# A change to a kernel

A Trainium2 kernel in raw Bass. Each change is traced through the code before it is run; then its result is given, and at the end why.

## The inputs

From the reference program:

~~~python
D_MODEL = 1024
BATCH = 1
SEQ = 256
DEPTH = 2
N_MIXERS = 4
N_CONV = (DEPTH + 3) // N_MIXERS
N_SGU = (DEPTH + 2) // N_MIXERS
N_GDN = (DEPTH + 1) // N_MIXERS
N_MLA = DEPTH // N_MIXERS
N_DENSE = (DEPTH + 1) // 2
N_MOE = DEPTH // 2
DEEPNORM_ALPHA = (2 * DEPTH) ** 0.25
DEEPNORM_BETA = (8 * DEPTH) ** -0.25
CONV_WIDTH = 31
SGU_CHUNK = 128
SGU_GROUPS = 8
SGU_HALF = 2 * D_MODEL
GDN_HEADS = 8
GDN_DK = 128
GDN_DV = 128
GDN_CONV = 4
GDN_CHUNK = 64
GDN_QKV = 2 * GDN_HEADS * GDN_DK + GDN_HEADS * GDN_DV
GDN_PROJ = GDN_QKV + GDN_HEADS * GDN_DV + 2 * GDN_HEADS
MLA_HEADS = 8
MLA_Q_RANK = 512
MLA_KV_RANK = 256
MLA_NOPE = 128
MLA_ROPE = 64
MLA_V = 128
ROPE_THETA = 10000.0
Q_BLOCK = 128
FFN_HIDDEN = 7 * D_MODEL // 2
N_EXPERTS = 8
TOP_K = 2
MOE_BLOCK = 256
kernel_name = "hybrid_conv_sgu_gdn_mla_moe_deepnorm_adaln"
~~~

The reference program's inputs, by name, type and shape:

~~~text
x: float32 [1, 256, 1024]
c: float32 [1, 1024]
positions: int32 [1, 256]
ada_w: float32 [2, 1024, 6144]
ada_b: float32 [2, 6144]
ln_g: float32 [2, 2, 1024]
ln_b: float32 [2, 2, 1024]
conv_w_in: float32 [1, 1024, 2048]
conv_dw: float32 [1, 31, 1024]
conv_dw_b: float32 [1, 1024]
conv_ln_g: float32 [1, 1024]
conv_ln_b: float32 [1, 1024]
conv_w_out: float32 [1, 1024, 1024]
sgu_w_in: float32 [1, 1024, 4096]
sgu_b_in: float32 [1, 4096]
sgu_ln_g: float32 [1, 2048]
sgu_ln_b: float32 [1, 2048]
sgu_w_s: float32 [1, 8, 128, 128]
sgu_b_s: float32 [1, 8, 128]
sgu_w_out: float32 [1, 2048, 1024]
gdn_w_in: float32 [0, 1024, 4112]
gdn_conv: float32 [0, 4, 3072]
gdn_a_log: float32 [0, 8]
gdn_dt_bias: float32 [0, 8]
gdn_norm_g: float32 [0, 128]
gdn_w_out: float32 [0, 1024, 1024]
mla_w_in: float32 [0, 1024, 832]
mla_q_norm_g: float32 [0, 512]
mla_kv_norm_g: float32 [0, 256]
mla_w_uq: float32 [0, 512, 1536]
mla_w_ukv: float32 [0, 256, 2048]
mla_w_out: float32 [0, 1024, 1024]
ffn_w_in: float32 [1, 1024, 7168]
ffn_w_out: float32 [1, 3584, 1024]
moe_router: float32 [1, 1024, 8]
moe_w_in: float32 [1, 8, 1024, 7168]
moe_w_out: float32 [1, 8, 3584, 1024]
~~~

## The kernel

This version passes the check below. Parts that the changes do not touch are left out, as marked.

~~~python
from contextlib import ExitStack
import concourse.bass as bass
from concourse import mybir
ALU = mybir.AluOpType
ACT = mybir.ActivationFunctionType
F32 = mybir.dt.float32
F32R = mybir.dt.float32r
I32 = mybir.dt.int32
U32 = mybir.dt.uint32
P = 128
BANK = 512
SLOTS = 7
UNIT = 2048
HALF = UNIT // 2
def hybrid_trunk(nc, x, c, ada_w, ada_b, ln_g, ln_b, conv_w_in, conv_dw, conv_dw_b, conv_ln_g,
                 conv_ln_b, conv_w_out, sgu_w_in, sgu_b_in, sgu_ln_g, sgu_ln_b, sgu_w_s, sgu_b_s,
                 sgu_w_out, ffn_w_in, ffn_w_out, moe_router, moe_w_in, moe_w_out, out):
    _, S, D = x.shape
    NT = S // P
    KC = D // P
    F = ffn_w_out.shape[1]
    NJ = F // BANK
    FC = F // P
    E = moe_router.shape[2]
    TAPS = conv_dw.shape[1]
    PADL = TAPS - 1
    HS = sgu_w_out.shape[1]
    HC = HS // P
    G = sgu_w_s.shape[1]
    GW = HS // G
    DEPTH = ada_w.shape[0]
    ALPHA = (2 * DEPTH) ** 0.25
    SEG = 6
    ADB = SEG * D // BANK
    XS = 32
    CAP = P + XS
    NCOL = E + 4
# ... lines 38 to 45 stand in the diff
        return w.rearrange("(k p) n -> p k n", p=P)[:, 4 * kh:4 * kh + 4, col:col + BANK]
    def out_unit(w, m):
        return w.rearrange("(k p) n -> p k n", p=P)[:, 2 * m:2 * m + 2, :]
    units, ada_at, split_at = [], [], []
    def add_ada(layer, b):
        for kh in range(2):
            ada_at.append(len(units))
            units.append(("ada", len(ada_at) - 1, in_unit(ada_w[layer], b * BANK, kh)))
    def add_split(ap):
        split_at.append(len(units))
        units.append(("split", len(split_at) - 1, ap))
    for b in range(4):
        add_ada(0, b)
    for blk in range(2):
        for col in (D, 0):
            for kh in range(2):
# ... lines 62 to 85 left out
    with ExitStack() as ctx:
        def sem(name):
            return ctx.enter_context(nc.semaphore(name))
# ... lines 89 to 98 left out
        ident = sb("ident", [P, P])
# ... lines 100 to 103 left out
        vcols = sb("vcols", [P, P])
# ... lines 105 to 110 left out
        wsT = sb("wsT", [P, G, P])
        bsT = sb("bsT", [P, G])
# ... lines 113 to 118 left out
        ps = ctx.enter_context(nc.psum_tensor("ps", [P, 8, BANK], F32))
        ARENA = 80
        sb("arena", [P, ARENA * 256])
        base = nc.sbuf_base - ARENA * 1024
        def at(kib, name, shape, dt=F32):
            return nc.alloc_sbuf_tensor_at(name, shape, dt, offset=int(base + kib * 1024))
        hT_hi = at(0, "hT_hi", [P, KC, S], F32R)
        hT_lo = at(8, "hT_lo", [P, KC, S], F32R)
        ztmp_early = at(8, "ztmp_early", [P, NT, D])
        ztmp_late = at(24, "ztmp_late", [P, NT, D])
        h32 = at(16, "h32", [P, KC, S])
        ypad = at(24, "ypad", [P, KC, PADL + S])
        ycv = at(34, "ycv", [P, KC, S])
        ysq = at(42, "ysq", [P, KC, S])
        y_hi = at(50, "y_hi", [P, KC, S], F32R)
        y_lo = at(58, "y_lo", [P, KC, S], F32R)
        sig = at(66, "sig", [P, 4, S])
# ... lines 136 to 141 stand in the diff
        dwrow = at(43, "dwrow", [TAPS, D])
        bsrow = at(47, "bsrow", [G, P])
        wsr = at(50, "wsr", [P, G, P])
        wsm = at(54, "wsm", [P, G, P])
        f_sil = at(16, "f_sil", [P, NT, BANK])
        f_hid = at(20, "f_hid", [P, NT, BANK])
        hid_hi = at(24, "hid_hi", [P, FC, S], F32R)
        hid_lo = at(52, "hid_lo", [P, FC, S], F32R)
        vv = at(24, "vv", [P, NT, HS])
        uu = at(40, "uu", [P, NT, HS])
        s_lng = at(56, "s_lng", [P, HS])
        s_lnb = at(64, "s_lnb", [P, HS])
        brow = at(72, "brow", [P, 2, BANK])
        uT_hi = at(0, "uT_hi", [P, HC, S], F32R)
        uT_lo = at(56, "uT_lo", [P, HC, S], F32R)
# ... lines 157 to 175 left out
        def small(name, cols, dt=F32):
            t = nc.alloc_sbuf_tensor_at(name, [P, *cols], dt, offset=base + small_at[0])
# ... lines 178 to 197 left out
        before = small("before", [E])
# ... lines 199 to 203 left out
        meta = small("meta", [XF + 1 + NCOL])
        metai = small("metai", [XF + 1 + NCOL], I32)
        landed = [sem(f"landed{i}") for i in range(SLOTS)]
        x_landed, vec_landed, misc_landed = sem("x_landed"), sem("vec_landed"), sem("misc_landed")
        rows_landed, gb_landed = sem("rows_landed"), sem("gb_landed")
        sln_landed = sem("sln_landed")
        brow_landed = [sem("brow_landed0"), sem("brow_landed1")]
        stored = sem("stored")
        lo_seen = sem("lo_seen")
        consts, pool_step, ws_masked = sem("consts"), sem("pool_step"), sem("ws_masked")
        hi_ready, lo_ready, half_used = sem("hi_ready"), sem("lo_ready"), sem("half_used")
        ada_used, ada_copied, ada_sums, ada_out = sem("ada_used"), sem("ada_copied"), sem("ada_sums"), sem("ada_out")
        vec_ps, vec_out, ws_ps, ws_out = sem("vec_ps"), sem("vec_out"), sem("ws_ps"), sem("ws_out")
        csil_ready, modb_ready, iota_ready = sem("csil_ready"), sem("modb_ready"), sem("iota_ready")
        pad_zero = sem("pad_zero")
# ... lines 219 to 224 stand in the diff
        y_done, ab_ready, rows_used = sem("y_done"), sem("ab_ready"), sem("rows_used")
        silu_out, hid_out, hidT_ps, hidT_hi, hidT_lo = (
            sem(n) for n in ("silu_out", "hid_out", "hidT_ps", "hidT_hi", "hidT_lo"))
        zb_out, gelu_out, vvar, vdev, v_normed, v_scaled, v_ready, sv_ps, gated, uT_ps, uT_hi_out, \
            uT_lo_out = (
            sem(n) for n in ("zb_out", "gelu_out", "vvar", "vdev", "v_normed", "v_scaled", "v_ready", "sv_ps", "gated", "uT_ps",
                             "uT_hi_out", "uT_lo_out"))
        logit_ps, mdif, mgate, mask_ready, rank_ps, meta_ready = (
            sem(n) for n in ("logit_ps", "mdif", "mgate", "mask_ready", "rank_ps", "meta_ready"))
        oneh_out, pick_ready, picked_ps, xe32_out, xe_hi_out, xe_ready = (
            sem(n) for n in ("oneh_out", "pick_ready", "picked_ps", "xe32_out", "xe_hi_out",
                             "xe_ready"))
        ggT_ps, ggT_out, ye_ready, spread_ps, acc_out = (
            sem(n) for n in ("ggT_ps", "ggT_out", "ye_ready", "spread_ps", "acc_out"))
        dve_step, dve_turn, dve_last = sem("dve_step"), sem("dve_turn"), sem("dve_last")
# ... lines 240 to 251 left out
        def _(sp):
# ... lines 253 to 257 left out
            for pos, (kind, n, src) in enumerate(units):
# ... lines 259 to 264 left out
                dst = ring[:, pos % SLOTS, :].rearrange("p (k n) -> p k n", k=src.shape[1])
                sp.dma_start(dst, src).then_inc(landed[pos % SLOTS], 16)
# ... lines 267 to 270 left out
            def expert(e, i, wholly):
                for u in range(FFU):
                    h = 2 * (MOE + u - SLOTS) + 2
                    if wholly is None:
                        sp.wait_ge(half_used, i * (2 * FFU) + h)
                    else:
                        sp.wait_ge(lo_ready, i * (2 * FFU) + h)
                        sp.sem_inc(lo_seen, 1)
                        sp.wait_ge(half_used, (i * (2 * FFU) + wholly[u >= SLOTS]) + (h - 4))
# ... lines 280 to 286 left out
                    dst = ring[:, u % SLOTS, :].rearrange("p (k n) -> p k n", k=k)
                    sp.dma_start(dst, src).then_inc(landed[u % SLOTS], 16)
# ... lines 289 to 298 left out
                    e = sp.value_load(metai[0:1, bass.ds(i - E, 1)], min_val=0, max_val=E - 1)
                    expert(e, i, freed(i))
                sp.nop()
            for t in range(NT):
                sp.wait_ge(x_ready, 2 * 3 + t + 1)
                sp.dma_start(out[0, tok(t), :], xs[:, t, :]).then_inc(stored, 16)
            sp.wait_ge(stored, 16 * NT)
        @block.gpsimd
        def _(pool):
            pool.memset(ident[:, :], 0.0).then_inc(pool_step, 1)
            pool.memset(ones[:, :], 1.0).then_inc(pool_step, 1)
            pool.memset(tri[:, :], 0.0).then_inc(pool_step, 1)
            pool.memset(sel4[:, :], 0.0).then_inc(pool_step, 1)
            pool.iota(iota_i[:, :], pattern=[[1, CAP]], base=0, channel_multiplier=0).then_inc(pool_step, 1)
            pool.wait_ge(pool_step, 5)
            pool.affine_select(out=ident[:, :], in_=ident[:, :], compare_op=ALU.not_equal, fill=1.0, base=0,
# ... lines 315 to 334 stand in the diff
                for t in range(NT):
                    pool.tensor_tensor(dst[:, t, :], xs[:, t, :], lng[:, :], ALU.mult).then_inc(pool_step, 1)
                pool.wait_ge(pool_step, 5 + NT * (q + 1))
                for t in range(NT):
                    pool.tensor_tensor(dst[:, t, :], dst[:, t, :], lnb[:, :], ALU.add).then_inc(rows_used, 1)
            def norm_rows(q):
                pool.wait_ge(rows_used, NT * q)
                pool.dma_start(lng[:, :], ln_g[q // 2, q % 2].partition_broadcast(P)).then_inc(rows_landed, 16)
                pool.dma_start(lnb[:, :], ln_b[q // 2, q % 2].partition_broadcast(P)).then_inc(rows_landed, 16)
            affine(0, xs)
            norm_rows(1)
            pool.dma_start(g1row[:, :], ada_b[1, 2 * D:3 * D].partition_broadcast(P)).then_inc(gb_landed, 16)
            pool.wait_ge(x_ready, 4)
            pool.dma_start(s_lng[:, :], sgu_ln_g[0].partition_broadcast(P)).then_inc(sln_landed, 16)
            pool.dma_start(s_lnb[:, :], sgu_ln_b[0].partition_broadcast(P)).then_inc(sln_landed, 16)
            for q in range(8):
# ... lines 351 to 358 left out
                if q in (5, 6):
# ... lines 360 to 362 left out
                    pool.tensor_tensor(vv[:, t, :], vv[:, t, :], s_lng[:, :], ALU.mult).then_inc(v_scaled, 1)
                    pool.wait_ge(v_scaled, t + 1)
                    pool.tensor_tensor(vv[:, t, :], vv[:, t, :], s_lnb[:, :], ALU.add).then_inc(v_ready, 1)
            affine(2, acc)
            norm_rows(3)
            def gate_slots(item, n):
                pool.wait_ge(oneh_out, n)
                pool.tensor_tensor(ggate[:, :, :], oneh[:, :, 0:P], gcol[:, :, item].broadcast_to([P, NT, P]), ALU.mult)
                for t in range(NT):
                    op = pool.tensor_tensor(ggx[:, t, :].rearrange("p (g n) -> p g n", g=4),
                                            oneh[:, t:t + 1, P:CAP].broadcast_to([P, 4, XS]),
                                            gcol[:, t:t + 1, item].broadcast_to([P, 4, XS]), ALU.mult)
# ... lines 375 to 384 left out
        def _(pe):
# ... lines 386 to 410 left out
            def turn_x(q, t):
                if q:
                    pe.wait_ge(x_ready, 2 * (q - 1) + t + 1)
                for k in range(KC):
                    mm = nc.tensor.transpose(ps[:, XB[t] + k // 4, (k % 4) * P:(k % 4 + 1) * P],
                                             xs[:, t, tok(k)], ident[:, :])
                mm.then_inc(xT_ps, 1)
            def out_unit_rows(h, hb, a_hi, a_lo, kc, nt, first, last, extra=None):
                pe.wait_ge(lo_ready, h + 1)
                for t in range(nt):
                    for dh in range(2):
                        mm = three(ps[:, YB[t] + dh, :], a_hi[:, kc, tok(t)], a_lo[:, kc, tok(t)],
                                   w_hi[:, hb, dh * BANK:(dh + 1) * BANK], w_lo[:, hb, dh * BANK:(dh + 1) * BANK],
                                   first, last)
                if extra is not None:
                    mm = extra_out(extra, hb % 2, kc)
                mm.then_inc(half_used, 1)
# ... lines 428 to 434 left out
            def in_unit_rows(h, hb, a_hi, a_lo, k0, nt, bank, extra=None):
# ... lines 436 to 440 left out
                mm.then_inc(half_used, 1)
            def first_block(h0, q):
                for t in range(NT):
                    pe.wait_ge(h_ready, 2 * q + t + 1)
                    for s in range(4):
# ... lines 446 to 450 left out
                        if t:
                            mm.then_inc(half_used, 1)
            def last_rows(h0, a_hi, a_lo, n):
                for t in range(NT):
                    for s in range(4):
# ... lines 456 to 464 left out
                        if t:
                            mm.then_inc(half_used, 1)
# ... lines 467 to 481 left out
            def swiglu(h0, c0, nt, a_hi, a_lo, hid, e_hi, e_lo, after, extra=False):
                for u in range(FFU):
# ... lines 484 to 487 left out
                    elif nt == NT and u >= FFU - 2:
                        if u == FFU - 2:
                            last_rows(h0 + (2 * FFU - 4), e_hi, e_lo, FC)
                    elif u < INU:
# ... lines 492 to 505 left out
                    if u % 4 == 1 and 5 <= u <= INU + 1:
# ... lines 507 to 509 left out
                        for t in range(nt):
                            for f in range(4):
                                mm = nc.tensor.transpose(ps[:, 4 + t, f * P:(f + 1) * P], hid[:, t, tok(f)],
                                                         ident[:, :])
                        if nt == 1:
                            mm = nc.tensor.transpose(ps[:, 5, 0:P], hidx[:, :], ident[:, :])
# ... lines 516 to 519 left out
            nc.tensor.transpose(ps[:, 6, 0:P], vecs[:, :], ident[:, :])
            nc.tensor.transpose(ps[:, 6, P:P + 48], vecs2[:, :], ident[0:48, 0:48]).then_inc(vec_ps, 1)
            pe.wait_ge(misc_landed, 64)
            for k in range(KC):
                nc.tensor.transpose(ps[:, 5, TAPS * k:TAPS * (k + 1)], dwrow[:, tok(k)], ident[0:TAPS, 0:TAPS])
            nc.tensor.transpose(ps[:, 5, 256:256 + G], bsrow[:, :], ident[0:G, 0:G]).then_inc(vec_ps, 1)
            pe.wait_ge(csil_ready, 1)
            pe.wait_ge(vec_out, 3)
# ... lines 528 to 531 left out
            for n in range(4):
# ... lines 533 to 537 left out
                if n == 0:
                    pe.wait_ge(ws_masked, 1)
                    for g in range(G):
                        mm = nc.tensor.transpose(ps[:, g // 4, (g % 4) * P:(g % 4 + 1) * P], wsm[:, g, :], ident[:, :])
                    mm.then_inc(ws_ps, 1)
            pe.wait_ge(h_ready, 2)
            pe.wait_ge(ws_out, 1)
            pe.wait_ge(ada_out, 4)
            for i in range(8):
                blk, part, kh = i // 4, (i % 4) // 2, i % 2
                if blk and kh == 0:
                    pe.wait_ge(glu_out if part else sig_out, 1)
                for s in range(2):
                    h = 2 * i + s
                    pe.wait_ge(lo_ready, h + 1)
                    for ch in range(4):
                        for kk in range(2):
                            k = 4 * kh + 2 * s + kk
                            w = slice(kk * BANK + ch * P, kk * BANK + (ch + 1) * P)
                            mm = three(ps[:, 4 * part + ch, 0:S], w_hi[:, h % 4, w], w_lo[:, h % 4, w],
                                       hT_hi[:, k, :], hT_lo[:, k, :], k == 0, k == KC - 1)
                    mm.then_inc(half_used, 1)
# ... lines 560 to 578 stand in the diff
                if ch % 4 == 0:
                    pe.wait_ge(squared, ch // 4 + 1)
                mm = nc.tensor.matmul(ps[:, 5, 0:S], ones[:, :], ysq[:, ch, :], start=(ch == 0), stop=(ch == KC - 1))
            mm.then_inc(var_ps, 1)
            pe.wait_ge(ada_out, ADB)
            pe.wait_ge(y_ready, 1)
            for kc in range(KC - 4):
                h = 2 * CONV_OUT + kc
                out_unit_rows(h, h % 4, y_hi, y_lo, kc, NT, kc == 0, False)
            pe.wait_ge(y_ready, 2)
            last_rows(2 * FFN - 4, y_hi, y_lo, KC)
            turn_x(1, 0)
            def ada_between(u):
                if u < INU and u % 2 and u // 2 < ADB:
                    ada_rows(ADB + u // 2, 6)
# ... lines 594 to 609 left out
            for t in range(NT):
# ... lines 611 to 613 left out
                for g in range(G):
# ... lines 615 to 617 left out
            for r in range(2 * NT * 2):
# ... lines 619 to 622 left out
                for f in range(4):
                    mm = nc.tensor.transpose(ps[:, XB[t] + m % 2, f * P:(f + 1) * P],
                                             uu[:, t, tok(4 * m + f)], ident[:, :])
# ... lines 626 to 661 left out
                        if extra:
                            mm = nc.tensor.matmul(ps[:, SB[t][dh], :], ggT[:, NT + t, :], yex[:, cols],
                                                  start=False, stop=True)
                mm.then_inc(spread_ps, 1)
            def spread_last(flag):
                with pe.If(flag > 0):
                    spread(True)
                with pe.Else():
                    spread(False)
                pe.nop()
            pe.wait_ge(pick_ready, 1)
            pick()
            pe.wait_ge(meta_ready, 1)
            items = pe.value_load(metai[0:1, 4:5], min_val=E, max_val=NCOL - 1)
            with pe.Fori(0, items) as i:
# ... lines 677 to 683 stand in the diff
                        pe.wait_ge(acc_out, i + 1)
                        for t in range(NT):
                            nc.tensor.transpose(ps[:, 6, tok(t)], ggate[:, t, :], ident[:, :])
                        for t in range(NT):
                            mm = nc.tensor.transpose(ps[:, 6, tok(NT + t)], ggx[:, t, :], ident[:, :])
                        mm.then_inc(ggT_ps, 1)
                    if u == INU + 3:
                        pe.wait_ge(pick_ready, i + 2)
                        pick()
                    if u == INU - 1:
                        pe.wait_ge(ggT_out, i + 1)
                pe.wait_ge(xe_ready, i * 2 + 2)
                h0, c0 = i * (2 * FFU) + 2 * MOE, i * NJ + NJ
                with pe.If(is_extra > 0):
                    pe.wait_ge(ye_ready, i + 1)
# ... lines 699 to 702 left out
            pe.wait_ge(ye_ready, items + 1)
            spread_last(pe.value_load(metai[0:1, bass.ds(items + XF, 1)], min_val=0, max_val=1))
        @block.scalar
        def _(act):
# ... lines 707 to 711 left out
            def split_unit(n):
                pos = split_at[n]
                for s in range(2):
                    h = 2 * n + s
                    if h >= 4:
                        act.wait_ge(half_used, h - 3)
# ... lines 718 to 723 left out
            def modulate(q, gain, shift, tiles=(0, 1)):
                for t in tiles:
# ... lines 726 to 728 left out
                    elif t == 0:
                        act.wait_ge(ab_ready, q)
                    for k in range(KC):
                        op = nc.scalar.activation(h32[:, k, tok(t)], ps[:, XB[t] + k // 4, (k % 4) * P:(k % 4 + 1) * P],
                                                  ACT.Identity, bias=shift[:, k:k + 1], scale=gain[:, k:k + 1])
# ... lines 734 to 744 left out
            def swiglu(h0, c0, nt, unit, sil, e_hi, after):
                for u in range(FFU):
                    unit(u)
                    if u % 4 == 3 and u < INU:
                        j = (u - 3) // 4
                        act.wait_ge(half_used, h0 + 2 * (4 * j + 2))
# ... lines 751 to 763 left out
                                                      ps[:, 4 + t, :].rearrange("p (k n) -> p k n", k=4), ACT.Copy)
                        op.then_inc(hidT_hi, 1)
                    after(u)
            act.dma_start(dwrow[:, :], conv_dw[0]).then_inc(misc_landed, 16)
            act.dma_start(bsrow[:, :], sgu_b_s[0]).then_inc(misc_landed, 16)
            act.dma_start(wsr[:, :, :], sgu_w_s[0].rearrange("g t s -> t g s")).then_inc(misc_landed, 16)
            act.dma_start(router[:, :, :], moe_router[0].rearrange("(k p) e -> p k e", p=P)).then_inc(misc_landed, 16)
            act.wait_ge(vec_out, 1)
            nc.scalar.activation(csil[:, :, :], vcols[:, 96:104].unsqueeze(2).broadcast_to([P, KC, 32]), ACT.Silu)\
                .then_inc(csil_ready, 1)
            for n in range(4):
                ada_copy(n, 6)
                if n == 1:
                    act.wait_ge(ws_ps, 1)
                    nc.scalar.activation(wsT[:, :, :], ps[:, 0:2, :].rearrange("p b (g n) -> p (b g) n", g=4), ACT.Copy)\
                        .then_inc(ws_out, 1)
# ... lines 780 to 785 stand in the diff
                    blk = i // 4
                    act.wait_ge(half_used, 8 * blk + 4)
# ... lines 788 to 803 stand in the diff
                    .then_inc(squared, 1)
            act.wait_ge(cvar, 1)
            nc.scalar.activation(cst[:, 2, :], cst[:, 1, :], ACT.Sqrt).then_inc(cdev, 1)
            for i in range(2):
                split_unit(CONV_OUT + i)
            for hf in range(2):
                act.wait_ge(normed, hf + 1)
                for ch in range(4 * hf, 4 * hf + 4):
                    op = nc.scalar.activation(ysq[:, ch, :], ycv[:, ch, :], ACT.Silu,
                                              bias=vcols[:, 120 + ch:121 + ch], scale=vcols[:, 112 + ch:113 + ch])
                op.then_inc(cact, 1)
            for i in range(2, 4):
                split_unit(CONV_OUT + i)
            next_stage(0, FFN)
            def ffn_unit(u):
                if u >= 2:
# ... lines 820 to 829 left out
                                     z[:, :, (q % 4) * BANK:(q % 4 + 1) * BANK], ACT.Gelu).then_inc(gelu_out, 1)
            for i in range(2, 18):
                split_unit(SGU + i)
                if i % 2:
                    gelu((i - 3) // 2)
                if i in (10, 12):
                    t = (i - 10) // 2
                    act.wait_ge(vvar, t + 1)
                    nc.scalar.activation(dev[:, t:t + 1], var[:, t:t + 1], ACT.Sqrt).then_inc(vdev, 1)
            for r in range(8):
                t, m = r % 2, r // 2
                act.wait_ge(uT_ps, r + 1)
                nc.scalar.activation(uT_hi[:, 4 * m:4 * m + 4, tok(t)],
                                     ps[:, XB[t] + m % 2, :].rearrange("p (k n) -> p k n", k=4), ACT.Copy)\
                    .then_inc(uT_hi_out, 1)
            for m in range(2, HC // 2):
# ... lines 846 to 851 stand in the diff
                              (2 * u + s) % 4, s == 0)
                return unit
            deviation(2, 0)
            modulate(3, ab[:, 2, 0, :], ab[:, 2, 1, :], (0,))
            deviation(2, 1)
            modulate(3, ab[:, 2, 0, :], ab[:, 2, 1, :], (1,))
            act.wait_ge(mdif, 1)
            nc.scalar.activation(tgate[:, :, 0:1], tdif[:, :, :], ACT.Sigmoid, scale=-1.0).then_inc(mgate, 1)
            nc.scalar.activation(tgate[:, :, 1:2], tdif[:, :, :], ACT.Sigmoid).then_inc(mgate, 1)
            def modulate_item():
                for k in range(KC):
                    op = nc.scalar.activation(xe32[:, k, :], ps[:, PB[k // 3], (k % 3) * CAP:(k % 3) * CAP + P],
                                              ACT.Identity, bias=ab[:, 2, 1, k:k + 1], scale=ab[:, 2, 0, k:k + 1])
                op.then_inc(xe32_out, 1)
            act.wait_ge(picked_ps, 1)
# ... lines 867 to 886 left out
        def _(dve):
# ... lines 888 to 892 left out
            def split_unit(n):
                for s in range(2):
                    h = 2 * n + s
                    dve.wait_ge(hi_ready, h + 1)
                    if h >= 4:
                        dve.wait_ge(half_used, h - 3)
# ... lines 899 to 901 left out
            def ada_take(n, bank):
                layer, b = n // ADB, n % ADB
                dve.wait_ge(ada_sums, n + 1)
                if b // 2 in (2, 5):
# ... lines 906 to 908 left out
                    op = nc.vector.scalar_tensor_tensor(out=row, in0=ps[:, bank, :], scalar=1.0, in1=row,
                                                        op0=ALU.add, op1=ALU.add)
                else:
                    op = nc.vector.tensor_tensor(mods[:, layer, b // 2, 4 * (b % 2):4 * (b % 2) + 4],
                                                 ps[:, bank, 4 * b:4 * b + 4],
                                                 modb[:, 48 * layer + 4 * b:48 * layer + 4 * b + 4], ALU.add)
# ... lines 915 to 920 left out
            def merge(q, layer, sh, sc):
                link(nc.vector.tensor_tensor(ab[:, q, 0, :], lncols[:, 0, q, :], mods[:, layer, sc, :], ALU.mult))
                link(nc.vector.tensor_tensor(ab[:, q, 1, :], lncols[:, 1, q, :], mods[:, layer, sc, :], ALU.mult))
                nc.vector.tensor_tensor(ab[:, q, 1, :], ab[:, q, 1, :], mods[:, layer, sh, :], ALU.add)\
                    .then_inc(ab_ready, 1)
            def variance(t, row, width, ready):
# ... lines 927 to 931 left out
                nc.vector.tensor_scalar(var[:, t:t + 1], mv[:, t, 1:2], 1e-5, None, ALU.add).then_inc(ready, 1)
            def standardise(t, row, out_row, ready, count):
                dve.wait_ge(ready, count)
                link(nc.vector.reciprocal(rstd[:, t:t + 1], dev[:, t:t + 1]))
                return nc.vector.tensor_scalar(out_row, row, mv[:, t, 0:1], rstd[:, t:t + 1], ALU.subtract, ALU.mult)
            def residual(q, t, grow):
                if t == 0:
                    dve.wait_ge(y_done, q + 1)
                else:
                    dve.wait_ge(half_used, 2 * (FFN, SGU, MOE)[q])
                ztmp = ztmp_late if q == 2 else ztmp_early
                y = ps[:, YB[t]:YB[t] + 2, :].rearrange("p a b -> p (a b)")
                link(nc.vector.tensor_tensor(ztmp[:, t, :], y, grow, ALU.mult))
                if q:
                    dve.wait_ge(rows_used, NT * (q - 1) + t + 1)
                link(nc.vector.scalar_tensor_tensor(out=xs[:, t, :], in0=xs[:, t, :], scalar=ALPHA,
                                                    in1=ztmp[:, t, :], op0=ALU.mult, op1=ALU.add))
# ... lines 949 to 958 left out
            def swiglu(h0, c0, nt, unit, sil, hid, e_hi, e_lo, after):
                for u in range(FFU):
                    unit(u)
                    if u % 4 == 1 and 5 <= u <= INU + 1:
                        j = (u - 5) // 4
                        dve.wait_ge(half_used, h0 + 2 * (4 * j + 4))
                        dve.wait_ge(silu_out, c0 + (j + 1))
                        dve.wait_ge(hidT_ps, c0 + j)
                        op = nc.vector.tensor_tensor(hid[:, 0:nt, :], ps[:, 2:2 + nt, :], sil[:, 0:nt, :], ALU.mult)
                        if nt == 1:
                            op = nc.vector.tensor_tensor(hidx[:, :], ps[:, 3, 0:P], silx[:, :], ALU.mult)
# ... lines 970 to 979 left out
            nc.vector.memset(ypad[:, :, 0:PADL], 0.0).then_inc(pad_zero, 1)
# ... lines 981 to 985 left out
            nc.vector.tensor_copy(vcols[:, :], ps[:, 6, 0:P]).then_inc(vec_out, 1)
            link(nc.vector.tensor_copy(lncols[:, :, :, :], ps[:, 6, P:P + 48].rearrange("p (v q k) -> p v q k", v=2, q=3)))
            dve.wait_ge(vec_ps, 2)
            nc.vector.tensor_copy(dwT[:, :, :], ps[:, 5, 0:KC * TAPS].rearrange("p (c k) -> p c k", c=KC))\
                .then_inc(vec_out, 1)
            nc.vector.tensor_copy(bsT[:, :], ps[:, 5, 256:256 + G]).then_inc(vec_out, 1)
            dve.wait_ge(vec_out, 3)
            link(nc.vector.tensor_copy(modb[:, :], vcols[:, 0:96]))
            for layer in range(2):
                for seg in (1, 4):
                    col = modb[:, 48 * layer + 8 * seg:48 * layer + 8 * seg + 8]
                    op = nc.vector.tensor_scalar(col, col, 1.0, None, ALU.add)
# ... lines 998 to 1004 left out
            def glu(blk):
                dve.wait_ge(sig_out, blk + 1)
                dve.wait_ge(half_used, 8 * blk + 8)
                nc.vector.tensor_tensor(ypad[:, 4 * blk:4 * blk + 4, PADL:], ps[:, 4:8, 0:S], sig[:, :, :],
                                        ALU.mult).then_inc(glu_out, 1)
            def taps(channels, first, last):
                for k in range(first, last):
                    for ch in channels:
                        src, w = ypad[:, ch, k:k + S], dwT[:, ch, k:k + 1]
                        if k == 0:
                            op = nc.vector.tensor_scalar(ycv[:, ch, :], src, w, vcols[:, 104 + ch:105 + ch],
                                                         ALU.mult, ALU.add)
                        else:
                            dve.wait_ge(dve_step, tap_step[ch])
                            op = nc.vector.scalar_tensor_tensor(out=ycv[:, ch, :], in0=src, scalar=w,
                                                                in1=ycv[:, ch, :], op0=ALU.mult, op1=ALU.add)
                        steps[0] += 1
                        op.then_inc(dve_step, 1)
                        tap_step[ch] = steps[0]
            def taps_done(channels):
                dve.wait_ge(dve_step, max(tap_step[ch] for ch in channels))
                nc.vector.memset(cst[:, 3, 0:1], 0.0).then_inc(taps_out, len(channels))
            tap_step = {}
            for i in range(2, 6):
                split_unit(i)
            glu(0)
            dve.wait_ge(glu_out, 1)
            dve.wait_ge(pad_zero, 1)
            taps((0, 1), 0, 4)
            split_unit(6)
            taps((0, 1), 4, 8)
            split_unit(7)
            taps((0, 1), 8, 12)
            glu(1)
            dve.wait_ge(glu_out, 2)
            taps((0, 1), 12, 20)
            ada_take(4, 1 + 4 % 3)
            taps((0, 1), 20, TAPS)
            ada_take(5, 1 + 5 % 3)
# ... lines 1044 to 1052 stand in the diff
            link(nc.vector.tensor_scalar(cst[:, 0, :], ps[:, 4, 0:S], 1.0 / D, None, ALU.mult))
            for hf in range(2):
                part = ycv[:, 4 * hf:4 * hf + 4, :]
                nc.vector.tensor_tensor(part, part, cst[:, 0:1, :].broadcast_to([P, 4, S]), ALU.subtract)\
                    .then_inc(centred, 1)
            dve.wait_ge(var_ps, 1)
            nc.vector.tensor_scalar(cst[:, 1, :], ps[:, 5, 0:S], 1.0 / D, 1e-5, ALU.mult, ALU.add).then_inc(cvar, 1)
            dve.wait_ge(cdev, 1)
            dve.wait_ge(centred, 2)
            link(nc.vector.reciprocal(cst[:, 3, :], cst[:, 2, :]))
            for hf in range(2):
                part = ycv[:, 4 * hf:4 * hf + 4, :]
                nc.vector.tensor_tensor(part, part, cst[:, 3:4, :].broadcast_to([P, 4, S]), ALU.mult)\
                    .then_inc(normed, 1)
            for i in range(2):
                split_unit(CONV_OUT + i)
# ... lines 1069 to 1089 left out
            def add_bias(q):
                dve.wait_ge(half_used, 2 * (SGU + 2 * q + 2))
                dve.wait_ge(brow_landed[q % 2], 16 * (q // 2 + 1))
                z = vv if q < 4 else uu
                for t in range(NT):
                    op = nc.vector.tensor_tensor(z[:, t, (q % 4) * BANK:(q % 4 + 1) * BANK],
                                                 ps[:, 2 * (q % 2) + t, :], brow[:, q % 2, :], ALU.add)
# ... lines 1097 to 1106 left out
            for t in range(NT):
                dve.wait_ge(sv_ps, t + 1)
                dve.wait_ge(gelu_out, 8)
                for g in range(G):
                    u_g = uu[:, t, g * GW:(g + 1) * GW]
                    op = nc.vector.scalar_tensor_tensor(
                        out=u_g, in0=ps[:, (0 if t else 4) + g // 2, (g % 2) * GW:(g % 2 + 1) * GW],
                        scalar=bsT[:, g:g + 1], in1=u_g, op0=ALU.add, op1=ALU.mult)
# ... lines 1115 to 1148 left out
            nc.vector.tensor_tensor(mask[:, :, :], mask1[:, :, :], mask2[:, :, :], ALU.add).then_inc(mask_ready, 1)
            dve.wait_ge(mgate, 2)
            for t in range(NT):
                op = nc.vector.tensor_scalar(gate1[:, t, :], mask1[:, t, :], tgate[:, t, 0:1], None, ALU.mult)
            link(op)
            for t in range(NT):
                op = nc.vector.scalar_tensor_tensor(out=gate[:, t, :], in0=mask2[:, t, :], scalar=tgate[:, t, 1:2],
                                                    in1=gate1[:, t, :], op0=ALU.mult, op1=ALU.add)
            dve.wait_ge(rank_ps, 1)
            dve.wait_ge(mask_ready, 1)
            for t in range(NT):
                op = nc.vector.scalar_tensor_tensor(out=rank1[:, t, :], in0=ps[:, 7, t * E:(t + 1) * E], scalar=1.0,
                                                    in1=mask[:, t, :], op0=ALU.add, op1=ALU.mult)
# ... lines 1162 to 1164 left out
            def choose(item):
                line = iota[:, :].unsqueeze(1).broadcast_to([P, NT, CAP])
                nc.vector.tensor_tensor(oneh[:, :, :], line, dest[:, :, item].broadcast_to([P, NT, CAP]),
                                        ALU.is_equal).then_inc(oneh_out, 1)
            def modulate_extra(step, n):
                dve.wait_ge(xe32_out, n)
                gain, shift = (ab[:, 2, v, :].unsqueeze(2).broadcast_to([P, KC, XS]) for v in range(2))
                for b in range(3):
                    k = slice(3 * b, min(3 * b + 3, KC))
                    picked = ps[:, PB[b], 0:(k.stop - k.start) * CAP].rearrange("p (k n) -> p k n", n=CAP)
                    op = nc.vector.tensor_tensor(xx[:, k, :], picked[:, :, P:CAP], gain[:, k, :], ALU.mult)
                step(op)
                nc.vector.tensor_tensor(xx[:, :, :], xx[:, :, :], shift, ALU.add).then_inc(xe_ready, 1)
            def take_rows():
                for g in range(4):
                    q, cols = slice(32 * g, 32 * g + 32), slice(g * (D // 4), (g + 1) * (D // 4))
                    nc.vector.tensor_tensor(yex[q, cols], ps[q, 1, 0:D // 4], g2row[q, 1, cols], ALU.mult)
                nc.vector.tensor_tensor(ye[:, :], ps[:, 6:8, :].rearrange("p a b -> p (a b)"), g2row[:, 1, :],
                                        ALU.mult).then_inc(ye_ready, 1)
            def add_rows():
                for t in range(NT):
                    for dh in range(2):
                        a = acc[:, t, dh * BANK:(dh + 1) * BANK]
                        op = nc.vector.tensor_tensor(a, ps[:, SB[t][dh], :], a, ALU.add)
# ... lines 1189 to 1193 left out
            for s in range(3):
                link(nc.vector.tensor_tensor(over[:, s + 1, E:], over[:, s, E:], over[:, s, E - 2 ** s:2 * E - 2 ** s],
                                             ALU.add))
            nc.vector.tensor_scalar(meta[:, 4:5], over[:, 3, 2 * E - 1:2 * E], float(E), None, ALU.add)
            link(nc.vector.tensor_tensor(before[:, :], over[:, 3, E:], over[:, 0, E:], ALU.subtract))
            for m in range(3):
                op = nc.vector.scalar_tensor_tensor(out=oh[:, m, :], in0=before[:, :], scalar=float(m),
                                                    in1=over[:, 0, E:], op0=ALU.is_equal, op1=ALU.mult)
            link(op)
            for m in range(3):
                op = nc.vector.tensor_tensor_reduce(junk[:, 5 * m, :], oh[:, m, :], iota[:, 0:E], 1.0, 0.0, ALU.mult,
                                                    ALU.add, meta[:, m:m + 1])
# ... lines 1206 to 1211 left out
            for m in range(3):
                for t in range(NT):
                    nc.vector.tensor_tensor_reduce(junk[:, 5 * m + 1 + 2 * t, :], oh[:, m, :], excess[:, t, :], 1.0,
                                                   -1.0, ALU.mult, ALU.add, dest[:, t, E + m:E + m + 1])
                    op = nc.vector.tensor_tensor_reduce(junk[:, 5 * m + 2 + 2 * t, :], oh[:, m, :], gate[:, t, :], 1.0,
                                                        0.0, ALU.mult, ALU.add, gcol[:, t, E + m:E + m + 1])
            link(op)
            dve.wait_ge(rows_used, 3 * NT)
            link(nc.vector.tensor_scalar(acc[:, :, :], acc[:, :, :], ALPHA, None, ALU.mult))
            dve.wait_ge(meta_ready, 1)
            items = dve.value_load(metai[0:1, 4:5], min_val=E, max_val=NCOL - 1)
            TURN = 1
            with dve.Fori(0, items) as i:
                turn = [0]
                def step(ins):
                    turn[0] += 1
                    ins.then_inc(dve_turn, 1)
                    dve.wait_ge(dve_turn, i * TURN + turn[0])
                def unit(u):
                    for s in range(2):
                        hb = (2 * u + s) % 4
                        dve.wait_ge(hi_ready, i * (2 * FFU) + (2 * (MOE + u) + s + 1))
                        dve.wait_ge(half_used, i * (2 * FFU) + (2 * (MOE + u) + s - 3))
# ... lines 1235 to 1241 stand in the diff
                        dve.wait_ge(spread_ps, i + 1)
                        add_rows()
                    if u == INU - 1:
                        dve.wait_ge(ggT_ps, i + 1)
                        choose(bass.ds(i + 1, 1))
                    if u == INU + 5:
                        modulate_extra(step, i + 2)
                swiglu(i * (2 * FFU) + 2 * MOE, i * NJ + NJ, 1, unit, e_sil, e_hid, eh_hi, eh_lo, between)
                assert turn[0] == TURN
            dve.wait_ge(half_used, items * (2 * FFU) + 2 * MOE)
            take_rows()
            dve.wait_ge(spread_ps, items + 1)
            add_rows()
            dve.wait_ge(acc_out, items + 1)
            for t in range(NT):
                variance(t, acc[:, t, :], D, var_ready)
            dve.wait_ge(rows_landed, 128)
            for t in range(NT):
                link(standardise(t, acc[:, t, :], xs[:, t, :], dev_ready, 6 + t + 1))
                link(nc.vector.tensor_tensor(xs[:, t, :], xs[:, t, :], lng[:, :], ALU.mult))
                nc.vector.tensor_tensor(xs[:, t, :], xs[:, t, :], lnb[:, :], ALU.add).then_inc(x_ready, 1)
# ... lines 1263 to 1281 left out
~~~

## The check

Each version is built for the chip and then run in the instruction-level simulator with its race detector on. The run must end, and the outputs must be finite and agree with the reference within bounds. A version can fail by a data race, a semaphore race, a deadlock, NaN or inf, wrong values, a read of memory that it has not written, or a refusal by the build. The simulator fills memory that was never written with NaN and refuses most reads of bytes that still belong to an earlier tile.

## Change 1, to the kernel above

~~~diff
--- before.py
+++ after.py
@@ -38,8 +38,8 @@
     INU = 4 * NJ
     OUTU = FC // 2
     FFU = INU + OUTU
-    DVE_CH = 5
-    DIAGS = (KC - DVE_CH) * TAPS
+    POOL_CH = (2, 3)
+    PE_CH = 7
     assert S <= 2 * CAP and E * CAP >= S and 4 * (CAP + 1) > 2 * S
     assert NT == 2 and KC == 8 and FC % 4 == 0 and FFU % SLOTS == 0 and SEG * D // P == 48
     def in_unit(w, col, kh):
@@ -136,6 +136,7 @@
         dwT = at(70, "dwT", [P, KC, TAPS])
         diag = at(71, "diag", [P, 8, P])
         cst = at(75, "cst", [P, 4, S])
+        prod = at(16, "prod", [P, 4, S])
         vecs = at(42, "vecs", [P, P])
         vecs2 = at(42.5, "vecs2", [48, P])
         iota_i = at(58, "iota_i", [P, CAP], I32)
@@ -219,6 +220,7 @@
         xT_ps, h32_out, h_ready = sem("xT_ps"), sem("h32_out"), sem("h_ready")
         sig_out, glu_out, diag_ready, diag_used = sem("sig_out"), sem("glu_out"), sem("diag_ready"), sem("diag_used")
         taps_out, dconv_out = sem("taps_out"), sem("dconv_out")
+        tap_product, tap_added = sem("tap_product"), sem("tap_added")
         mean_ps, centred, squared, var_ps, cvar, cdev, normed, cact, y_ready = (
             sem(n) for n in ("mean_ps", "centred", "squared", "var_ps", "cvar", "cdev", "normed", "cact", "y_ready"))
         var_ready, dev_ready, x_ready = sem("var_ready"), sem("dev_ready"), sem("x_ready")
@@ -315,20 +317,30 @@
                                pattern=[[-1, P]], channel_multiplier=1).then_inc(consts, 1)
             pool.affine_select(out=tri[:, :], in_=tri[:, :], compare_op=ALU.is_ge, fill=1.0, base=0,
                                pattern=[[-1, P]], channel_multiplier=1).then_inc(consts, 1)
+            pool.wait_ge(misc_landed, 64)
+            pool.affine_select(out=wsm[:, :, :], in_=wsr[:, :, :], compare_op=ALU.is_ge, fill=0.0, base=0,
+                               pattern=[[0, G], [-1, P]], channel_multiplier=1).then_inc(ws_masked, 1)
+            pool.wait_ge(vec_out, 2)
+            def diagonal(n):
+                if n >= 8:
+                    pool.wait_ge(diag_used, n - 7)
+                pool.tensor_tensor(diag[:, n % 8, :], ident[:, :], dwT[:, PE_CH, n:n + 1].broadcast_to([P, P]),
+                                   ALU.mult).then_inc(diag_ready, 1)
+            for n in range(8):
+                diagonal(n)
+            pool.wait_ge(half_used, 4)
             for row, seg, layer in ((g1row[:, :], 2, 0), (g2row[:, 0, :], 5, 0), (g2row[:, 1, :], 5, 1)):
                 pool.dma_start(row, ada_b[layer, seg * D:(seg + 1) * D].partition_broadcast(P)).then_inc(gb_landed, 16)
             pool.dma_start(lng[:, :], ln_g[0, 0].partition_broadcast(P)).then_inc(rows_landed, 16)
             pool.dma_start(lnb[:, :], ln_b[0, 0].partition_broadcast(P)).then_inc(rows_landed, 16)
-            pool.wait_ge(misc_landed, 64)
-            pool.affine_select(out=wsm[:, :, :], in_=wsr[:, :, :], compare_op=ALU.is_ge, fill=0.0, base=0,
-                               pattern=[[0, G], [-1, P]], channel_multiplier=1).then_inc(ws_masked, 1)
-            pool.wait_ge(vec_out, 2)
-            for n in range(DIAGS):
-                ch, k = DVE_CH + n // TAPS, n % TAPS
-                if n >= 8:
-                    pool.wait_ge(diag_used, n - 7)
-                pool.tensor_scalar(diag[:, n % 8, :], ident[:, :], dwT[:, ch, k:k + 1], None,
-                                   ALU.mult).then_inc(diag_ready, 1)
+            for n in range(2 * (TAPS - 1)):
+                ch = POOL_CH[n % 2]
+                pool.wait_ge(tap_product, n + 3)
+                if n >= 2:
+                    pool.wait_ge(tap_added, n - 1)
+                pool.tensor_tensor(ycv[:, ch, :], ycv[:, ch, :], prod[:, n % 4, :], ALU.add).then_inc(tap_added, 1)
+                if n % 2 and 8 + n // 2 < TAPS:
+                    diagonal(8 + n // 2)
             def affine(q, dst):
                 pool.wait_ge(rows_landed, 32 * (q + 1))
                 pool.wait_ge(xT_ps, 2 * (q + 1) + 2)
@@ -560,19 +572,19 @@
             pe.wait_ge(glu_out, 2)
             for n in range(4, ADB):
                 ada_rows(n, 0)
-                for m in range(DIAGS * (n - 4) // 8, DIAGS * (n - 3) // 8):
-                    ch, k = DVE_CH + m // TAPS, m % TAPS
-                    pe.wait_ge(diag_ready, m + 1)
-                    nc.tensor.matmul(ps[:, ch, 0:S], diag[:, m % 8, :], ypad[:, ch, k:k + S],
+                for k in range(TAPS * (n - 4) // 8, TAPS * (n - 3) // 8):
+                    pe.wait_ge(diag_ready, k + 1)
+                    nc.tensor.matmul(ps[:, PE_CH, 0:S], diag[:, k % 8, :], ypad[:, PE_CH, k:k + S],
                                      start=(k == 0), stop=(k == TAPS - 1)).then_inc(diag_used, 1)
                 pe.wait_ge(ada_out, n - 2)
                 ada_finish(n, 1 + n % 3)
-            order = (0, 1, 5, 6, 7, 2, 3, 4)
-            for n, ch in enumerate(order):
+            for n, ch in enumerate((0, 1, PE_CH, *POOL_CH, 4, 5, 6)):
                 if n in (0, 5):
                     pe.wait_ge(taps_out, 2 if n == 0 else 5)
                 if n == 2:
-                    pe.wait_ge(dconv_out, KC - DVE_CH)
+                    pe.wait_ge(dconv_out, 1)
+                if n == 3:
+                    pe.wait_ge(tap_added, 2 * (TAPS - 1))
                 mm = nc.tensor.matmul(ps[:, 4, 0:S], ones[:, :], ycv[:, ch, :], start=(n == 0), stop=(n == KC - 1))
             mm.then_inc(mean_ps, 1)
             for ch in range(KC):
@@ -677,7 +689,7 @@
                 was_extra = pe.value_load(metai[0:1, bass.ds(i + XF, 1)], min_val=0, max_val=1)
                 is_extra = pe.value_load(metai[0:1, bass.ds(i + (XF + 1), 1)], min_val=0, max_val=1)
                 def between(u):
-                    if u == 1:
+                    if u == 2:
                         pe.wait_ge(ye_ready, i + 1)
                         spread_last(was_extra)
                     if u == 4:
@@ -780,6 +792,21 @@
             modulate(0, mods[:, 0, 1, :], mods[:, 0, 0, :])
             split_unit(0)
             split_unit(1)
+            tap = [0]
+            def tap_products(last):
+                for k in range(tap[0], last):
+                    for m, ch in enumerate(POOL_CH):
+                        n = 2 * k + m - 2
+                        if k == 0:
+                            act.wait_ge(glu_out, 1)
+                            act.wait_ge(pad_zero, 1)
+                        elif n >= 4:
+                            act.wait_ge(tap_added, n - 3)
+                        dst = prod[:, n % 4, :] if k else ycv[:, ch, :]
+                        bias = 0.0 if k else vcols[:, 104 + ch:105 + ch]
+                        nc.scalar.activation(dst, ypad[:, ch, k:k + S], ACT.Identity, bias=bias,
+                                             scale=dwT[:, ch, k:k + 1]).then_inc(tap_product, 1)
+                tap[0] = max(tap[0], last)
             for i in range(2, 8):
                 split_unit(i)
                 if i % 4 == 3:
@@ -788,16 +815,13 @@
                     if blk:
                         act.wait_ge(glu_out, 1)
                     nc.scalar.activation(sig[:, :, :], ps[:, 0:4, 0:S], ACT.Sigmoid).then_inc(sig_out, 1)
-            done = 0
             for n in range(4, ADB + 1):
                 if n < ADB:
                     ada_copy(n, 0)
-                while (done + 1) * TAPS <= DIAGS * (n - 4) // 8:
-                    ch = DVE_CH + done
-                    done += 1
-                    act.wait_ge(diag_used, done * TAPS)
-                    nc.scalar.activation(ycv[:, ch, :], ps[:, ch, 0:S], ACT.Identity, bias=vcols[:, 104 + ch:105 + ch])\
-                        .then_inc(dconv_out, 1)
+                    tap_products(TAPS * (n - 3) // 8)
+            act.wait_ge(diag_used, TAPS)
+            nc.scalar.activation(ycv[:, PE_CH, :], ps[:, PE_CH, 0:S], ACT.Identity, bias=vcols[:, 104 + PE_CH:105 + PE_CH])\
+                .then_inc(dconv_out, 1)
             for hf in range(2):
                 act.wait_ge(centred, hf + 1)
                 nc.scalar.activation(ysq[:, 4 * hf:4 * hf + 4, :], ycv[:, 4 * hf:4 * hf + 4, :], ACT.Square)\
@@ -846,6 +870,8 @@
                 split_unit(SGU_OUT + m)
             def moe_unit(i):
                 def unit(u):
+                    if u == 3:
+                        act.wait_ge(ye_ready, i + 1)
                     for s in range(2):
                         act.wait_ge(half_used, i * (2 * FFU) + (2 * (MOE + u) + s - 3))
                         split(u % SLOTS, i * (16 * FFU // SLOTS) + 16 * ((MOE_AT + u) // SLOTS + 1), None,
@@ -1044,9 +1070,9 @@
             taps_done((0, 1))
             for n in range(6, ADB):
                 k = TAPS * (n - 6) // 6
-                taps((2, 3, 4), k, TAPS * (n - 5) // 6)
+                taps((4, 5, 6), k, TAPS * (n - 5) // 6)
                 ada_take(n, 1 + n % 3)
-            taps_done((2, 3, 4))
+            taps_done((4, 5, 6))
             dve.wait_ge(ada_out, ADB)
             merge(0, 0, 3, 4)
             dve.wait_ge(mean_ps, 1)
@@ -1235,7 +1261,7 @@
                         nc.vector.tensor_tensor(w_lo[:, hb, :], ring[:, u % SLOTS, s * HALF:(s + 1) * HALF],
                                                 w_hi[:, hb, :].bitcast(F32), ALU.subtract).then_inc(lo_ready, 1)
                 def between(u):
-                    if u == 0:
+                    if u == 1:
                         dve.wait_ge(half_used, i * (2 * FFU) + 2 * MOE)
                         take_rows()
                     if u == 3:
~~~

### Trace

1. Hunks in order.
 - Constants: `DVE_CH`, `DIAGS` replaced by `POOL_CH = (2, 3)`, `PE_CH = 7`.
 - `prod` at 16 KiB, [P,4,S], S=256: 4 KiB, 16..20.
 - Semaphores `tap_product`, `tap_added`.
 - Pool: `ws_masked` and eight diagonals move ahead of the row DMAs; `half_used` 4 gates those DMAs; 60 adds into `ycv` channels 2, 3, interleaved with diagonals 8..30.
 - PE: 31 diagonal matmuls into bank 7; new order and waits for the mean; `spread_last` moves from u==1 to u==2.
 - ACT: `tap_products` writes `ycv` 2, 3 and `prod`; one `dconv_out`; wait on `ye_ready` at u==3 of an item.
 - DVE: taps for 4, 5, 6 instead of 2, 3, 4; `take_rows` moves from u==0 to u==1.

2. `prod` against `h32` (16..24). Can ACT overwrite `h32` while the hi/lo split still reads it? The first `prod` write follows ACT's `glu_out` 1. DVE's `glu(0)` waits `half_used` 8, and PE's first convolution half follows `pe.wait_ge(h_ready, 2)`. That orders the split first. At the other end, `h32` is rewritten by the stage-1 modulate, after PE's `turn_x(1, 0)`, which follows PE's wait `tap_added` 60 in program order. `ztmp_early` ends at 16 and `f_sil`, `f_hid` come later in the FFN. The allocations on lines 157 to 175 are left out; among those printed nothing else live covers 16..20 here.

3. Early Pool order. Does gating the DMAs on `half_used` 4 close a cycle? PE's first four halves need `ws_out` 1, `ada_out` 4, `h_ready` 2. `ws_masked` now precedes the gate, and `misc_landed` 64 is the four ACT DMAs. `ada_take` of n=0..3 has b//2 equal to 0 or 1, outside `(2, 5)`. The first user of `g1row` is `ada_take(4)`, after DVE's `glu(1)`. No cycle. The diagonals read `ident` after `vec_out` 2, which needs PE transposes using `ident`, so the select that made it is ordered as long as PE awaited the constants (that line is left out). `dwT` is what `vec_out` 2 announces. All operands are in SBUF, so the Trainium skill's rule that GpSimd cannot touch PSUM is kept.

4. Counts of the tap pipeline. k=0: `tap_product` becomes 1, 2, with `ycv[:, 2]`, `ycv[:, 3]` seeded with bias and tap 0. For k>=1, n=2k+m-2 gives count n+3.
 - Pool n=0 waits 3: product 0 and both seeds done. n=1 waits 4. n=2 waits 5 and `tap_added` 1, the previous add to channel 2.
 - Middle n=30: waits 33 and `tap_added` 29, which is add 28, same channel.
 - Last n=59: waits 62 = 2*31, the total ACT makes.
 - ACT refilling slot n%4 waits `tap_added` n-3: n=4 waits 1 (add 0, slot 0); n=59 waits 56 (add 55, slot 3).
 Each read and overwrite is ordered by a semaphore. GpSimd elementwise work stays in one core's own partitions, yet the same-channel chain also has its wait.

5. Can ACT, Pool and PE block each other? ACT's targets for n=4..11 are 3, 7, 11, 15, 19, 23, 27, 31; PE does diagonals 0..2, 3..6, 7..10, up to 27..30.
 - n=4: products reach index 3, no `tap_added` wait. PE does diagonals 0..2 from the eight prepared.
 - n=5: the last product, 11, waits `tap_added` 8. Add 7 comes after diagonals 8, 9, 10, the last waiting `diag_used` 3: PE's n=4 provides it.
 - n=6: PE needs `diag_ready` 11, so diagonal 10, made after add 5, which needs 8 products; ACT's n=5 gives 14.
 - n=11: the last product waits `tap_added` 56; add 55 is past the last diagonal, 30, made after n=45 and waiting `diag_used` 23, which PE has after n=9. PE needs `diag_ready` 31, hence 48 products; ACT has 54 after n=10.
 ACT's `ada_copy(n)` needs PE's `ada_rows(n)`, issued before PE's diagonals of that n. DVE's taps wait on neither Pool's nor ACT's products. No deadlock appears.

6. Diagonal slots: diagonal 8 waits `diag_used` 1, so slot 0 has been read; diagonal 30 waits 23, matmul 22, slot 6. In bank 7, the GLU data are read by `glu(1)` and PE waits `glu_out` 2. Start is k==0, stop k==30, one group in that bank. ACT reads after `diag_used` 31. The Trainium skill (PSUM) makes a bank shared by two engines at once an error; here ACT reads 7 while PE goes on in other banks.

7. Mean. The order (0, 1, 7, 2, 3, 4, 5, 6) covers each channel once. `taps_out` 2 covers 0, 1; `dconv_out` 1 covers 7; `tap_added` 60 covers 2, 3; `taps_out` 5 = 2+3 covers 4, 5, 6 at index 5. DVE's centring follows `mean_ps`, thus all adds. Biases use `104 + ch` in all three writers; every channel gets 31 taps.

8. ACT operands: `scale=dwT[:, ch, k:k + 1]` is a [P,1] pointer, which the skill allows for ScalarE. `ypad` 2, 3 come from block 0, and `glu_out` 1 and `pad_zero` 1 are awaited. `dwT` is ordered through PE's `vec_out` 3 before any convolution half.

9. `take_rows` at u==1: could it hang? DVE's unit 1 waits `half_used` up to h0 + 2 + 1 - 3 = h0, all earlier halves. So `ye_ready` needs no half of the present item. PE's extra branch waits `ye_ready` i+1 before its body and gets it. ACT's wait at u==3 is fed by the same event. PE's spread after unit 2 needs DVE's unit 2, behind `take_rows`; DVE's `add_rows` at u==3 needs that spread, and DVE's unit 3 needs only four halves. No cycle.

10. `take_rows` reads banks 1, 6, 7. Formerly it came before unit 1's `lo_ready`; now PE's units 0 and 1 may overlap it. The printed `hidx` uses bank 3 for the up part, and ACT's wait for four halves points to gate in units 0 and 1, bank 0, with the extra in bank 1; those bank lines are left out. With an extra, PE waited `ye_ready`. Unit 2 needs `lo_ready` issued behind `take_rows`. ACT's reading of the gate bank, extra part in bank 1 included, would have lost its ordering, since four halves no longer imply `take_rows`; `act.wait_ge(ye_ready, i + 1)` comes first in unit 3, ahead of that read.

11. Spread after unit 2: do its banks `SB` meet the up accumulation in 2 or 3? `SB` is not printed. In the earlier kernel unit 2 followed the spread without waiting for `acc_out`, while `add_rows` came at u==3; a bank 2 or 3 in `SB` would have been overwritten there, and bank 0 is live gate data. Four remaining banks, 4..7, fit, and PE waits `acc_out` at u==4 before transposing into bank 6 and, from u==5, bank 4. The move leaves those orders.

12. Weighing. The riskiest new access is ACT reading the gate banks beside DVE's later `take_rows`; the added `ye_ready` wait at u==3 closes it. The tap pipeline closes by exact counts. The remaining doubt lies in left-out allocations and the hidden bank tuples. The forecast is a pass.

Verdict before the run: it passes the check (chance of passing: 83 in 100).

### Result

The version passed the check.

## Why change 1 passed

A near version failed with a data race:

~~~text
PsumBankConflict: PSUM bank conflict (core 0): Activation READ(ps) and the earlier DVE READ(ps) both use PSUM bank 1, partitions 0-31, and nothing orders them: the earlier instruction is DVE instruction #593 and engine Activation is only synchronized with DVE instructions through #592.
Prior Instruction I-9976 : DVE TensorTensor wait:S[half_used]>=R[DVE_tmp_9971] out=[dt.float32@yex_97_set:[[1024, 32], [1, 256]]] in=[dt.float32@ps_set+512:[[4096, 32], [1, 256]], dt.float32@g2row_set+1024:[[2048, 32], [1, 256]]] op=AluOpType.mult 
[cut]
~~~

From that version to this one:

~~~diff
--- before.py
+++ after.py
@@ -871,4 +871,6 @@
             def moe_unit(i):
                 def unit(u):
+                    if u == 3:
+                        act.wait_ge(ye_ready, i + 1)
                     for s in range(2):
                         act.wait_ge(half_used, i * (2 * FFU) + (2 * (MOE + u) + s - 3))
~~~

The place that could most easily break is PSUM bank 1 in the expert loop. The change moves DVE's `take_rows()` from `u == 0` to `u == 1`; it reads `ps[q, 1, 0:D // 4]` for the previous item's extra rows. ACT's SiLU at u == 3 waits `half_used` for `h0 + 2 * (4 * j + 2)`, with j = 0 four halves of the present item.

PE can supply those four halves from units 0 and 1. DVE's unit 1 issues its `lo_ready` increments before `between(1)`, so the four halves no longer imply that `take_rows` has finished. What orders the two engines now is `act.wait_ge(ye_ready, i + 1)` at u == 3, since `ye_ready` is incremented by the last product of `take_rows`.

The near version lacks only that wait. Its message names an Activation READ and an earlier DVE TensorTensor, whose input `ps_set+512` is bank 1 and whose output is `yex_97_set`, with ACT synchronised one DVE instruction short. The Activation instruction is cut from the message, so that it is the SiLU is likely.

The deciding rule is the PSUM skill page's, and the message enforces it: two engines on one bank and quadrant must be ordered, reads against reads included.

On a chip. No chip run of this version is shown, and a pass in the simulator leaves that open.

The trace in hindsight. The forecast was right. Step 10 decided it: it found that four halves stop implying `take_rows` and that the `ye_ready` wait restores the order; step 12 named the same access as the riskiest. The near run bears this out. Steps 10 and 11 inferred the gate bank and `SB` from left-out lines; the message confirms bank 1 for the ACT read, and the pass settles for the checker that the spread's new place raised no conflict. Step 2's unseen allocations are likewise settled for that run only. The tap counts recompute: the last add waits 62 products, the last `prod` refill waits 56 adds.

To carry over. When a PSUM read moves later past a unit's semaphore increments, check which other engine relied on those increments to stay off the same bank, reads included, and that a wait which implies the moved read's completion replaces them.
